# A change to a kernel

A Trainium2 kernel in raw Bass. Each change is traced through the code before it is run; then its result is given, and at the end why.

## The inputs

From the reference program:

~~~python
D_MODEL = 1024
BATCH = 1
SEQ = 256
DEPTH = 2
CTX_LEN = 256
GRID_W = 64
N_MIXERS = 2
N_LAYERS_A = (DEPTH + 1) // 2
N_LAYERS_B = DEPTH // 2
BRANCH_WIDTH = D_MODEL
DA_HEAD_DIM = 64
DA_HEADS = BRANCH_WIDTH // (2 * DA_HEAD_DIM)
DA_QK_WIDTH = DA_HEADS * 2 * DA_HEAD_DIM
DA_IN_WIDTH = 2 * DA_QK_WIDTH + 2 * BRANCH_WIDTH
GQ_HEAD_DIM = 128
GQ_HEADS = BRANCH_WIDTH // GQ_HEAD_DIM
GQ_KV_HEADS = 2
GQ_Q_WIDTH = GQ_HEADS * GQ_HEAD_DIM
GQ_KV_WIDTH = GQ_KV_HEADS * GQ_HEAD_DIM
GQ_IN_WIDTH = GQ_Q_WIDTH + 2 * GQ_KV_WIDTH + BRANCH_WIDTH
ROPE_THETA = 10000.0
Q_BLOCK = 128
NORM_EPS = 1e-6
DEPTH_2 = 1
CHUNK = 64
HEAD_DIM = 64
MIX_WIDTH = D_MODEL
A_WIDTH = MIX_WIDTH // 2
B_WIDTH = MIX_WIDTH - A_WIDTH
A_HEADS = A_WIDTH // HEAD_DIM
B_HEADS = B_WIDTH // HEAD_DIM
KV_LATENT = 128
IDX_HEADS = 4
IDX_DIM = 32
TOPK_MAX = 256
NUM_BUCKETS = 32
MAX_DISTANCE = 128
ROPE_BASE = 10000.0
RMS_EPS = 1e-6
GN_EPS = 1e-5
IN_WIDTH = sum(IN_SIZES)
_drawn_inputs = setup_inputs
def setup_inputs(seed=0):
    out = dict(first_inputs(seed))
    for name, value in second_inputs(seed + 1).items():
        if name != "x":
            out[name + "_2"] = value
    return out
def setup_inputs(seed=0):
    import zlib
    import numpy as np
    out = dict(_drawn_inputs(seed))
    spreads = {}
    factors = {'b_qk_g': 3.729,
     'q_norm_w_2': 8.0,
     'k_norm_w_2': 8.0,
     'kv_norm_w_2': 8.0,
     'rel_bias_2': 14.674,
     'ret_gn_w_2': 103.063,
     'ret_gn_b_2': 93.225,
     'norm2_w_2': 13.773}
    for name, (base, spread) in spreads.items():
        noise = np.random.default_rng([zlib.crc32(name.encode()), seed]).standard_normal(out[name].shape)
        drawn = base * np.exp(spread * noise) if base else spread * noise
        out[name] = __import__('jax').numpy.asarray(drawn.astype(out[name].dtype))
    for name, factor in factors.items():
        out[name] = (out[name] * factor).astype(out[name].dtype)
    return out
~~~

## The kernel

This version passes the check below. Parts that the changes do not touch are left out, as marked.

~~~python
import math
from contextlib import ExitStack
import concourse.bass as bass
from concourse import mybir
F32 = mybir.dt.float32
F32R = mybir.dt.float32r
ALU = mybir.AluOpType
ACTF = mybir.ActivationFunctionType
AX_X = mybir.AxisListType.X
P = 128
D = 1024
KT = D // P
XT = 2
NT = 4
COLS = 512
HALF_KT = 4
RING = 3
RAW = 6
HEADS = 8
# ... lines 20 to 29 left out
C_SILU, C_PRE, C_ADAB, C_KV, C_SUB, N_COLS = 0, 16, 32, 80, 81, 82
FIRST, SECOND = range(HALF_KT), range(HALF_KT, KT)
class Sequence:
    def __init__(self, moved):
        self.moved, self.count, self.last = moved, {}, None
    def note(self, ins, sem):
        self.count[sem.name] = self.count.get(sem.name, 0) + 1
        self.last = (sem, self.count[sem.name])
    def freed(self, ins, name):
        self.last = self.moved(name)
COLS_IN0 = [4, 0, 1, 2, 3, 5, 6, 7]
BY_FEATURES = range(1, 5)
BESIDE_IN0 = {(c, 3): ("ada1", c) for c in range(4)}
# ... lines 43 to 50 stand in the diff
        return [(stage, c, h) for h in range(2)]
    plan = []
    for c in range(8):
        plan += both("in0", c)
        for t in range(NT):
            if (c, t) in BESIDE_IN0:
                plan += both(*BESIDE_IN0[(c, t)])
        if c == 4:
            plan += both("ada0g", 1)
# ... lines 60 to 74 stand in the diff
    if stage.startswith("ada"):
        return [0]
    if stage == "out0":
        return [0, 1, 2, 3] if chunk else TILES0
# ... lines 79 to 81 left out
GATE1_BLOCKS = [(3, 1, 0)] + [(3, 1, k) for k in range(1, KT)] + [(4, t, k) for t in range(XT) for k in range(KT)]
# ... lines 83 to 87 left out
ASIDE = {("out1", 1, 1), ("in2", 1, 1), ("in2", 3, 1), ("out2", 0, 0), ("gu", 0, 0), ("down", 0, 0)}
# ... lines 89 to 95 left out
def banks_plan():
    order = {b: [] for b in range(8)}
    place = {}
    def put(name, bank):
        place[name] = (bank, len(order[bank]))
        order[bank].append(name)
# ... lines 102 to 105 left out
    def units(stage, chunks):
# ... lines 107 to 109 left out
    def norm(stage, ks=range(KT)):
# ... lines 111 to 125 left out
    for c in range(6):
        for t in range(NT):
# ... lines 128 to 131 left out
            if (c, t) in BESIDE_IN0:
                stage, part = BESIDE_IN0[(c, t)]
# ... lines 134 to 150 left out
    units("out0", range(1))
    for t in range(XT):
        gemm_unit("out0", 1, t)
        put(("out0", 1, XT + t), 6 + t)
    norm("norm1")
    units("in1", range(3))
# ... lines 157 to 174 stand in the diff
            put(("turn_o1", t, h), 4 - 2 * t + h)
    for c, t in BY_TILE:
        gemm_unit("out1", c, t)
# ... lines 178 to 183 left out
    units("in2", range(2, 6))
# ... lines 185 to 226 left out
def block_kernel(nc, a, out):
    loads = loads_plan()
    load_no = {key: n for n, key in enumerate(loads)}
# ... lines 230 to 233 left out
    with ctx:
        def sb(name, shape, dt=F32):
            return ctx.enter_context(nc.sbuf_tensor(name, shape, dt))
        def sem(name):
            return ctx.enter_context(nc.semaphore(name))
        with ExitStack() as parts:
            rest_k = parts.enter_context(nc.sbuf_tensor("rest_k", [P, HEADS, NT * P], F32R))
            act_hi = parts.enter_context(nc.sbuf_tensor("act_hi", [P, KT, NT * P], F32R))
            act_lo = parts.enter_context(nc.sbuf_tensor("act_lo", [P, KT, NT * P], F32R))
            w_lo = parts.enter_context(nc.sbuf_tensor("w_lo", [P, RAW, 2048], F32R))
            parts.enter_context(nc.sbuf_tensor("w_hi_place", [P, RING, 2048], F32R))
# ... lines 245 to 254 left out
        kT = sb("kT", [P, HEADS, NT * P])
# ... lines 256 to 263 left out
        cols = sb("cols", [P, P])
        silu_t = sc[0:16, 7, 0:256].rearrange("p (a n) -> p a n", a=2)
        cstat = sb("cstat", [P, KT, 32])
        sel = sb("sel", [P, 2, P])
        ones = sb("ones", [P, P], F32R)
# ... lines 269 to 285 left out
        gate1 = kT[:].rearrange("p h n -> p (h n)")[:, 3 * D:4 * D]
# ... lines 287 to 320 left out
        psum = ctx.enter_context(nc.psum_tensor("psum", [P, 8, COLS], F32))
        toep_dram = nc.dram_tensor("toep_scratch", (HEADS, COLS), F32, kind="Internal").ap()
        landed = [sem(f"raw_landed{i}") for i in range(RAW)]
# ... lines 324 to 328 left out
        s_v, s_a, s_g = sem("vector_seq"), sem("scalar_seq"), sem("pool_seq")
# ... lines 330 to 359 left out
        s_sumused, s_summed, s_sumsplit = sem("summed_half_used"), sem("gate_sum_ready"), sem("gate_sum_split")
# ... lines 361 to 365 left out
        def mod_rows(l, c):
            if l == 0:
                return mrow[:, c * COLS:(c + 1) * COLS]
            return sc[:, 5 + c % 2, :] if c < HALF_KT else mrow1g[:, (c - 4) * COLS:(c - 3) * COLS]
# ... lines 370 to 375 left out
        ss_post = {("out0", t): 12 + 2 * t for t in range(NT)}
        ss_post.update({("out1", t): 20 + 2 * t for t in range(XT)})
        ss_lat, ss_ka = 24, 26
        def half_src(stage, c, h):
            rows = slice(h * HALF_KT * P, (h + 1) * HALF_KT * P)
            def cut(w, lo, n):
# ... lines 382 to 387 stand in the diff
                return [cut(a["ada_w"][1], c * COLS, COLS)]
            if stage == "in0":
                return [cut(a["a_w_in"][0], COLS_IN0[c] * COLS, COLS)]
            if stage in ("out0", "out1"):
                return [cut(a["w_out"][int(stage[3])], c * COLS, COLS)]
            if stage == "in1":
                return [cut(a["b_w_in"][0], c * COLS, COLS)]
            if stage == "in2":
                return [cut(a["w_in_2"][0], *IN2[c])]
            if stage == "out2":
                return [cut(a["w_out_2"][0], c * COLS, COLS)]
            if stage == "gu":
                return [cut(a["w_gate_2"][0], c * FFN_COLS, FFN_COLS), cut(a["w_up_2"][0], c * FFN_COLS, FFN_COLS)]
# ... lines 401 to 433 left out
        def raw_view(n):
            return raw[:, n % RAW, 0:half_size(loads[n])].rearrange("p (k n) -> p k n", n=half_width(loads[n]))
# ... lines 436 to 441 left out
        for g, (stage, c, h) in enumerate(halves):
# ... lines 443 to 453 left out
        for g, key in enumerate(halves):
            slots.append(RING if key in ASIDE else in_ring % RING)
            in_ring += key not in ASIDE
            last = last_in.get(slots[g])
# ... lines 458 to 460 left out
        landed_at, n_landed = {}, [0] * RAW
        for n, (stage, c, h) in enumerate(loads):
            n_landed[n % RAW] += 32 if stage == "gu" else 16
# ... lines 464 to 471 stand in the diff
                firsts += 1
                emptied[n] = (s_adaused, firsts)
            else:
                b, at = place[(stage, c, 0)]
                emptied[n] = (full[b], at + 1)
# ... lines 477 to 496 left out
        def _(sp):
            def load(dst, src, s):
                sp.dma_start(dst, src).then_inc(s, 16)
            def stream(n):
                if n >= RAW:
                    sp.wait_ge(*emptied[n - RAW])
                dst = raw_view(n)
                parts = half_src(*loads[n])
                if len(parts) == 1:
                    sp.dma_start(dst, parts[0]).then_inc(landed[n % RAW], 16)
                else:
                    for i, part in enumerate(parts):
                        sp.dma_start(dst[:, :, i * FFN_COLS:(i + 1) * FFN_COLS], part).then_inc(landed[n % RAW], 16)
# ... lines 510 to 574 left out
        def bank_full(name):
            return full[place[name][0]]
# ... lines 577 to 581 left out
        def moved(name):
            b, n = place[name]
            return free[b], n + 1
# ... lines 585 to 591 left out
        def features0(n, s):
            h, tokens = n % HEADS, tile_cols(XT * s, XT)
            if n < HEADS:
                return round_q[:, h, tokens].rearrange("p (t n) -> p t n", t=XT), rest_steps[:, :, h, s, :], 0.125
            return [buf[:, h, tokens].rearrange("p (t n) -> p t n", t=XT) for buf in (round_k, rest_k)] + [1.0]
        def rotated0(n):
            return sc[:, 1, XT * P * (n % 2):XT * P * (n % 2 + 1)]
# ... lines 599 to 604 stand in the diff
            return rstd[:, n0:n0 + 1]
        def queries1(h, t):
            return [round_q[:, h, tile_cols(XT * rest + t)] for rest in range(2)]
        def keys1(h, cols1):
# ... lines 609 to 621 left out
        for stage, count in (("turn_o0", 8), ("norm1", 8), ("norm1c", 8), ("turn_o1", 4), ("norm2", 4),
                             ("turn_o2", 4), ("norm3", 4), ("hidden", 2 * FFN_STEPS)):
# ... lines 624 to 644 left out
        def _(pe):
# ... lines 646 to 664 left out
            def gemm_unit(stage, c, t, ks=range(KT)):
# ... lines 666 to 669 left out
                for k in ks:
                    h, kk = divmod(k, HALF_KT)
# ... lines 672 to 675 left out
                    hi, lo = hi_block(g0 + h, kk), lo_block(g0 + h, kk)
                    if stage == "in0" and c in BY_FEATURES:
# ... lines 678 to 682 left out
                        elif k == KT - 1:
                            mm.then_inc(bank_full(name), 1)
# ... lines 685 to 693 left out
                    elif k == KT - 1:
                        mm.then_inc(bank_full(name), 1)
            def ada_half(stage, c, h):
                name = (stage, c, 0)
                o = psum[:, place[name][0], :] if h else begin(name)
                if stage == "ada0":
                    n = 2 * c + h
                    pe.wait_ge(ada0_landed[n], 32)
                    w = ada0_bufs[n]
                else:
                    n = load_no[(stage, c, h)]
                    pe.wait_ge(landed[n % RAW], landed_at[n])
                    w = raw_view(n)
                for kk in range(HALF_KT):
                    mm = pe.matmul(o[32 * kk:32 * kk + 32, :], cstat[:, h * HALF_KT + kk, :], w[:, kk, :],
                                   start=(h == 0), stop=(h == 1))
                if h:
                    mm.then_inc(bank_full(name), 1)
                elif stage != "ada0":
                    mm.then_inc(s_adaused, 1)
            def mod_columns(l, c):
                rows = mod_rows(l, c)
                pe.wait_ge(*moved((f"ada{l}", c, 0)))
                name = (f"mod{l}", c)
                o = begin(name)
                for blk in range(HALF_KT):
                    mm = pe.matmul(o[:, 2 * blk:2 * blk + 2], rows[:, blk * P:(blk + 1) * P], sel[:, :, 0],
                                   start=True, stop=True)
                mm.then_inc(bank_full(name), 1)
# ... lines 723 to 731 stand in the diff
                hi, lo = gate_parts(s, c)
                pe.matmul(o, ones[:], hi, start=True, stop=False)
                pe.matmul(o, ones[:], lo, start=False, stop=True).then_inc(bank_full(name), 1)
            def norm(stage, ks=range(KT)):
# ... lines 736 to 740 left out
                if stage == "norm1c":
                    for k in ks:
# ... lines 743 to 746 left out
                        if k % 2:
                            mm.then_inc(bank_full(name), 1)
                    return
                for k in ks:
# ... lines 751 to 753 left out
                    mm.then_inc(bank_full((stage, k)), 1)
            def norm_tile(stage, t):
                pe.wait_ge(s_xn, xn_base[stage] + t + 1)
                for h in range(2):
# ... lines 758 to 761 left out
                    mm.then_inc(bank_full((stage, t, h)), 1)
            def to_feature(stage, tiles, src, parts=(0, 1)):
                for t in tiles:
                    pe.wait_ge(s_tok, tok_base[stage] + feature_no(stage, t) + 1)
                    for h in parts:
# ... lines 767 to 771 left out
                        mm.then_inc(bank_full((stage, t, h)), 1)
# ... lines 773 to 848 left out
            units = [(c, t) for c in range(6) for t in range(NT)]
# ... lines 850 to 861 left out
            def values0(p):
# ... lines 863 to 870 left out
                mm.then_inc(bank_full(("pv0", p)), 1)
            for p in range(NT * HEADS):
# ... lines 873 to 878 left out
                if p in (0, 8):
                    for t in range(NT):
                        pe.wait_ge(*moved(("in0", 5 * (p // 8), t)))
# ... lines 882 to 895 left out
            gemm_unit("out0", 1, 0)
            gemm_unit("out0", 1, 1)
            gemm_unit("out0", 1, 2, FIRST)
            gemm_unit("out0", 1, 3, FIRST)
            gemm_unit("out0", 1, 2, SECOND)
            norm("norm1", FIRST)
            gemm_unit("out0", 1, 3, SECOND)
            norm("norm1", SECOND)
            units = [(c, t) for c in range(3) for t in gemm_tiles("in1", c)]
            for n in range(len(units) + 2):
                if n < len(units):
                    gemm_unit("in1", *units[n])
                if n >= 2:
# ... lines 909 to 921 stand in the diff
            def scores1(p):
                t, h = divmod(p, HEADS)
                o = begin(("s1", p))
# ... lines 925 to 928 left out
                pe.matmul(o, q_lo, k_hi, start=False, stop=True).then_inc(bank_full(("s1", p)), 1)
            def values1(p):
                t, h = divmod(p, HEADS)
                pe.wait_ge(*moved(("t1", p)))
# ... lines 933 to 937 left out
                mm.then_inc(bank_full(("pv1", p)), 1)
# ... lines 939 to 942 left out
            for p in range(XT * HEADS):
                pe.wait_ge(*moved(("s1", p)))
                turn_probs(("t1", p), sc[:, p % 2, :], NT)
                for c, t, k in BESIDE_ATTENTION1.get(p, ()):
                    gemm_unit("in1", c, t, ks=range(k, k + 1))
                if p + 2 < XT * HEADS:
                    scores1(p + 2)
                values1(p)
# ... lines 951 to 956 stand in the diff
            gemm_unit("out1", 1, 1, FIRST)
            norm_tile("norm2", 0)
            gemm_unit("out1", 1, 1, SECOND)
# ... lines 960 to 962 left out
            pe.matmul(o[0:HEADS, :], relb[:], onehot, start=True, stop=True).then_inc(bank_full(("bias",)), 1)
# ... lines 964 to 969 left out
            for t in range(XT):
                pe.wait_ge(*moved(("in2", 0, t)))
# ... lines 972 to 974 left out
                mm.then_inc(bank_full(("turn_c", t)), 1)
            gemm_unit("in2", 1, 1, SECOND)
            for t in range(XT):
                pe.wait_ge(*moved(("turn_c", t)))
            def index_dots(t):
                for i in range(4):
# ... lines 981 to 983 left out
                    pe.matmul(o[:, 0:n], iqT[rows, tile_cols(t)], ikT[rows, 0:n], start=True, stop=True).then_inc(bank_full(("idx", t, i)), 1)
            index_dots(0)
            for t in range(XT):
                o = begin(("latent", t))
                pe.matmul(o[:, 0:P], cT[:, tile_cols(t)], w_ukv[:].rearrange("p a d -> p (a d)"),
                              start=True, stop=True).then_inc(bank_full(("latent", t)), 1)
# ... lines 990 to 992 left out
            for t in range(XT):
                pe.wait_ge(*moved(("in2", 1, t)))
# ... lines 995 to 1116 left out
            def down(j, tiles=range(XT)):
# ... lines 1118 to 1120 left out
                for t in tiles:
                    pe.wait_ge(*moved(("turn_h", j, t)))
                    for c in range(2):
                        w = slice(c * COLS, (c + 1) * COLS)
                        o = down_out[(t, c)]
                        for i in range(2):
                            k = 2 * (j % 2) + i
                            x_hi, x_lo = act_hi[:, k, tile_cols(XT + t)], act_lo[:, k, tile_cols(XT + t)]
                            hi, lo = hi_columns(g, i, c), lo_block(g, i)[:, w]
# ... lines 1130 to 1153 left out
        def _(act):
            seq = Sequence(moved)
            done_halves = [0]
            def split_through(g):
                while done_halves[0] <= min(g, len(halves) - 1):
# ... lines 1159 to 1163 left out
                    for hi, weights, _ in split_parts(n):
                        ins = act.activation(hi, weights, ACTF.Copy)
                    seq.note(ins.then_inc(s_whi, 1), s_whi)
                    done_halves[0] += 1
            def run_chunk(stage, c, unit, before_norm=False, ahead=4):
                g0 = half_no[(stage, c, 0)]
                tiles = gemm_tiles(stage, c)
                for t in tiles:
                    if t == tiles[-1] and not before_norm:
                        split_through(g0 + 3)
                    unit(c, t)
                if not before_norm:
                    split_through(g0 + ahead)
            def square_sum(name, src, dst_junk, accum=None):
                act.wait_ge(*seq.last)
                if accum is None:
                    ins = act.activation(dst_junk, src, ACTF.Square)
                else:
                    ins = act.activation(dst_junk, src, ACTF.Square, accum_out=accum)
# ... lines 1183 to 1198 left out
            def round_block(h, kk):
# ... lines 1200 to 1202 left out
                done = s_whi if kk == HALF_KT - 1 else s_blockhi
# ... lines 1204 to 1206 left out
            def to_feature(stage, tiles, parts=(0, 1)):
                for t in tiles:
                    act.wait_ge(*finished(features_used(stage, t)))
                    for h in parts:
# ... lines 1211 to 1213 left out
                        if stage == "turn_o0":
                            ins = act.activation(dst, ps, ACTF.Identity, scale=cols[:, C_SUB:C_SUB + 1], bias=zero[:])
                        else:
                            ins = act.activation(dst, ps, ACTF.Copy)
                        seq.note(ins.then_inc(s_h, 1), s_h)
            def move(dst, name, n=COLS, scale=1.0, wait_for=None):
                act.wait_ge(*finished(name))
                if wait_for:
                    act.wait_ge(*finished(wait_for))
                src = psum[0:dst.shape[0], place[name][0], 0:n]
                if len(dst.shape) == 3:
                    src = src.rearrange("p (k n) -> p k n", k=dst.shape[1])
                seq.freed(act.activation(dst, src, ACTF.Copy, scale=scale).then_inc(bank_free(name), 1), name)
# ... lines 1227 to 1281 left out
            def unit0(c, t):
# ... lines 1283 to 1290 left out
                if before in BESIDE_IN0:
                    stage, part = BESIDE_IN0[before]
# ... lines 1293 to 1305 left out
            def out0(p):
# ... lines 1307 to 1348 left out
            def out_unit(stage, c, t):
# ... lines 1350 to 1356 left out
                ins = act.activation(zbuf[:, NT - 1, 0:COLS] if c else sc[:, 7, :], ps, ACTF.Square, accum_out=ss[:, n0 + c:n0 + c + 1])
# ... lines 1358 to 1373 left out
            def modulated1(stage, k):
# ... lines 1375 to 1388 left out
                ins = act.activation(features1(stage, k), ps, ACTF.Identity, scale=scale, bias=bias)
                if s:
                    seq.note(ins.then_inc(s_modc, 1), s_modc)
                else:
                    seq.freed(ins.then_inc(bank_free(name), 1), name)
# ... lines 1394 to 1408 left out
            units1 = [(c, t) for c in range(3) for t in gemm_tiles("in1", c)]
# ... lines 1410 to 1416 left out
            def unit1(c, t):
                n = unit_no[(c, t)]
                if n >= 2:
                    move_turned1(("turn1", *units1[n - 2]))
                if (c, t) == (1, 1):
                    norm_square("norm1", 3, 3)
                name = ("in1", c, t)
                act.wait_ge(*finished(name))
                ps = psum[:, place[name][0], :]
                if n >= 2:
                    act.wait_ge(s_powin, pow_at[("qk1", *units1[n - 2])][0] + 1)
                w = 4 if c < 2 else 2
# ... lines 1429 to 1437 stand in the diff
                    normed1(3)
                for k in NORM_IN1.get((c, t), ()):
                    modulated1("norm1c", k)
            for c in range(3):
                run_chunk("in1", c, unit1, ahead=4 if c == 1 else 3)
            for u in units1[-2:]:
# ... lines 1444 to 1451 left out
            def round_piece(i):
# ... lines 1453 to 1455 left out
                if not i:
                    act.wait_ge(landed[load_no[halves[n]] % RAW], landed_at[load_no[halves[n]]])
                    if slot_free[n]:
                        act.wait_ge(*slot_free[n])
                ins = act.activation(hi, weights, ACTF.Copy)
                if i:
                    seq.note(ins.then_inc(s_whi, 1), s_whi)
                    done_halves[0] += 1
                else:
                    seq.note(ins.then_inc(s_a, 1), s_a)
            exp1(0)
            z_units1 = [(c, t) for c in (3, 4) for t in range(XT)]
            for p in range(XT * HEADS):
# ... lines 1469 to 1472 left out
                move(sc[:, 6 + p % 2, :], ("t1", p), wait_for=("pv1", p - 2) if p >= 2 else None)
# ... lines 1474 to 1559 left out
            def exp2(p):
                act.wait_ge(s_mx, (NT + XT) * HEADS + p + 1)
                n = sparse_keys(p // 4)
                for e in range(2):
                    v = sc[:, p % 2, n * e:n * e + n]
                    done = s_ex if e else s_a
# ... lines 1566 to 1660 left out
        def _(dve):
            seq = Sequence(moved)
            done_halves = [0]
            def split_through(g):
                while done_halves[0] <= min(g, len(halves) - 1):
                    n = done_halves[0]
                    dve.wait_ge(s_whi, n + 1)
                    for hi, weights, rest in split_parts(n):
                        ins = dve.tensor_tensor(rest, weights, hi.bitcast(F32), ALU.subtract)
                    seq.note(ins.then_inc(s_wlo, 1), s_wlo)
                    done_halves[0] += 1
            def run_chunk(stage, c, unit, before_norm=False, ahead=4):
                g0 = half_no[(stage, c, 0)]
                tiles = gemm_tiles(stage, c)
                for t in tiles:
                    if t == tiles[-1] and not before_norm:
                        split_through(g0 + 3)
                    unit(c, t)
                if not before_norm:
                    split_through(g0 + ahead)
            def split_piece(i):
# ... lines 1682 to 1689 left out
                ins = dve.tensor_tensor(rest, weights, hi.bitcast(F32), ALU.subtract)
# ... lines 1691 to 1716 left out
            def to_feature(stage, tiles, parts=(0, 1)):
                for t in tiles:
                    dve.wait_ge(*finished(features_used(stage, t)))
                    for h in parts:
# ... lines 1721 to 1724 left out
                        lo, hi = act_lo[:, r, tile_cols(t)], act_hi[:, r, tile_cols(t)].bitcast(F32)
                        if stage == "turn_o0":
                            ins = dve.scalar_tensor_tensor(out=lo, in0=ps, scalar=cols[:, C_SUB:C_SUB + 1], in1=hi,
                                                           op0=ALU.mult, op1=ALU.subtract)
                        else:
                            ins = dve.tensor_tensor(lo, ps, hi, ALU.subtract)
                        seq.freed(ins.then_inc(bank_free(name), 1), name)
            def rope(src, table, heads, half, dst, src_name=None, on_done=None):
# ... lines 1733 to 1745 left out
                ins = dve.tensor_tensor(tb[:, :, 1, :], x[:, :, 0, :], sins[1], ALU.mult)
# ... lines 1747 to 1775 left out
            seq.freed(dve.tensor_copy(cols[:, 16:N_COLS], psum[:, place[("cols",)][0], 16:N_COLS]).then_inc(bank_free(("cols",)), 1), ("cols",))
# ... lines 1777 to 1794 left out
            def first_sums(n):
# ... lines 1796 to 1799 left out
                for w in range(2):
                    b0 = C_ADAB + KT * w + 2 * n
                    b = cols[:, b0:b0 + 2].unsqueeze(2).broadcast_to((P, 2, 2))
                    ins = dve.tensor_tensor(mod[:, 0, 1 - w, r], ps[:, 2 * w:2 * w + 2], b, ALU.add)
# ... lines 1804 to 1826 left out
            def split_block(h, kk):
# ... lines 1828 to 1833 left out
                done = s_wlo if last else s_blocklo
# ... lines 1835 to 1860 left out
            def rest_x(n):
                hi, lo, scale = features0(n, 0)
# ... lines 1863 to 1866 left out
            def rotate0(n):
# ... lines 1868 to 1876 left out
                hi, lo, scale = features0(n, 1)
# ... lines 1878 to 1892 left out
            def gate_block(c, s, k):
                h, kk = divmod(k, HALF_KT)
# ... lines 1895 to 1901 left out
                value, total = cols[:, 8 * s + k:8 * s + k + 1], gate_sum(s, c)
                dve.wait_ge(*seq.last)
                if k:
                    ins = dve.scalar_tensor_tensor(out=total, in0=w, scalar=value, in1=total, op0=ALU.mult, op1=ALU.add)
                else:
                    ins = dve.tensor_scalar(total, w, value, None, ALU.mult)
                done = s_summed if k == KT - 1 else s_v
# ... lines 1909 to 1966 left out
            def gated(t, heads=range(HEADS)):
# ... lines 1968 to 1970 left out
                for h in heads:
                    z = gate_units[:, h // HALF_KT, t, tile_cols(h % HALF_KT)]
                    done = s_tok if h == HEADS - 1 else s_v
# ... lines 1974 to 2012 left out
            for c in range(2):
                for s in range(2):
                    hi, lo = gate_parts(s, c)
                    total = gate_sum(s, c)
                    seq.note(dve.tensor_scalar(hi, total, 1.0, None, ALU.mult).then_inc(s_v, 1), s_v)
                    dve.wait_ge(*seq.last)
                    seq.note(dve.tensor_tensor(lo, total, hi.bitcast(F32), ALU.subtract).then_inc(s_sumsplit, 1), s_sumsplit)
            dve.wait_ge(s_par1, 64)
            def gates1(c):
                nm = ("gate1", 0, c)
                r = slice(c * COLS, (c + 1) * COLS)
                dve.wait_ge(*finished(nm))
                seq.freed(dve.tensor_tensor(gate1[:, r], psum[:, place[nm][0], :], k_flat[:, D + c * COLS:D + (c + 1) * COLS],
                                            ALU.add).then_inc(bank_free(nm), 1), nm)
                dve.wait_ge(*seq.last)
                seq.note(dve.tensor_tensor(gate1[:, r], gate1[:, r], k_flat[:, 2 * D + c * COLS:2 * D + (c + 1) * COLS], ALU.mult)
                         .then_inc(s_v, 1), s_v)
            def gates0(c):
                r = slice(c * COLS, (c + 1) * COLS)
                dve.wait_ge(*finished(("gate0", 0, c)))
                dve.wait_ge(*finished(("gate0", 1, c)))
                for s in range(2):
                    nm = ("gate0", s, c)
                    seq.freed(dve.tensor_tensor(sc[:, 2 * c + s, :], psum[:, place[nm][0], :], k_flat[:, r],
                                                ALU.add).then_inc(bank_free(nm), 1), nm)
                for s in range(2):
# ... lines 2039 to 2044 stand in the diff
                seq.note(dve.tensor_tensor(y_tok[:, t, 0:COLS], y_tok[:, t, 0:COLS], gate[:, 0:COLS], ALU.mult).then_inc(s_v, 1), s_v)
            def post_mean(l, t):
                stage = f"out{l}"
                gate = gate1 if l else gate0[:, t // XT, :]
# ... lines 2049 to 2051 left out
                seq.note(dve.tensor_tensor(ss[:, n0:n0 + 1], ss[:, n0:n0 + 1], ss[:, n0 + 1:n0 + 2], ALU.add).then_inc(s_v, 1), s_v)
# ... lines 2053 to 2058 left out
            def residual(l, t):
# ... lines 2060 to 2062 left out
                seq.note(dve.scalar_tensor_tensor(out=xs[:, t, :], in0=y_tok[:, t, :], scalar=rs((f"post{l}", t)),
                                                   in1=xs[:, t, :], op0=ALU.mult, op1=ALU.add).then_inc(s_res, 1), s_res)
# ... lines 2065 to 2071 left out
            def lo1(stage, k):
                s = 0 if stage == "norm1" else 1
                r = slice(XT * P * s, XT * P * (s + 1))
                if stage == "norm1" and k % 2:
                    dve.wait_ge(s_h, h_base[stage] + k + 1)
                    seq.freed(dve.tensor_scalar(features1(stage, k), psum[:, place[(stage, k)][0], 0:XT * P], mod[:, 1, 0, k, s:s + 1],
                                                mod[:, 1, 1, k, s:s + 1], ALU.mult, ALU.add).then_inc(bank_free((stage, k)), 1), (stage, k))
                if s:
                    dve.wait_ge(s_modc, k + 1)
                else:
                    dve.wait_ge(*moved((stage, k)))
                seq.note(dve.tensor_tensor(act_lo[:, k, r], features1(stage, k), act_hi[:, k, r].bitcast(F32),
                                            ALU.subtract).then_inc(s_act, 1), s_act)
                if s and k % 2:
                    free_bank((stage, k // 2))
            gates0(0)
            run_chunk("out0", 0, lambda c, t: None)
            gates0(1)
# ... lines 2090 to 2096 stand in the diff
            for k in SECOND:
                lo1("norm1", k)
            post_mean(0, 2)
            residual(0, 2)
# ... lines 2101 to 2108 left out
            units1 = [(c, t) for c in range(3) for t in gemm_tiles("in1", c)]
            unit_no = {u: n for n, u in enumerate(units1)}
            def turned_rest1(n):
                name = ("turn1", *units1[n])
                c, t = units1[n]
                hi, lo, scale = turned1(c, t)
                dve.wait_ge(s_turnhi, n + 1)
                ps = psum[:, place[name][0], 0:COLS if c < 2 else 256].rearrange("p (k n) -> p k n", n=P)
                seq.freed(dve.scalar_tensor_tensor(out=lo, in0=ps, scalar=scale, in1=hi.bitcast(F32), op0=ALU.mult,
                                                   op1=ALU.subtract).then_inc(bank_free(name), 1), name)
            def unit1(c, t):
                rotate1(c, t)
                if unit_no[(c, t)] >= 2:
                    turned_rest1(unit_no[(c, t)] - 2)
            def rotate1(c, t):
# ... lines 2124 to 2131 left out
                seq.note(dve.tensor_reduce(ss[:, n0:n0 + w], sc[:, 5 + n % 2, 0:w * P].rearrange("p (h d) -> p h d", d=P),
                                            AX_X, ALU.add).then_inc(s_v, 1), s_v)
                dve.wait_ge(*seq.last)
                mean_power(key, ss[:, n0:n0 + w], w, 1.0 / P)
                nm = ("turn1", c, t)
                rot_free(nm)
                if c < 2:
                    rope(psum[:, place[name][0], :], (rope_q[:, 0, t], rope_q[:, 1, t]), w, 64, rot_buf(nm), name)
# ... lines 2140 to 2147 stand in the diff
                    for k in features[0:2]:
                        lo1("norm1c", k)
                    features = features[2:]
                r, buf = rs(key), sc[:, 5 + n % 2, w * P:2 * w * P] if t < XT else rot_buf(nm)
                dve.wait_ge(s_vals, t + 1)
                for h in range(w):
                    ins = dve.scalar_tensor_tensor(out=buf[:, tile_cols(h)], in0=psum[:, place[name][0], tile_cols(h)],
                                                   scalar=r[:, h:h + 1], in1=qk_g[:, 1, :],
                                                   op0=ALU.mult, op1=ALU.mult)
                    if h == w - 1:
                        seq.freed(ins.then_inc(bank_free(name), 1), name)
                    else:
                        seq.note(ins.then_inc(s_v, 1), s_v)
                while t and features:
                    lo1("norm1c", features.pop(0))
                if t < XT:
                    rope(buf, (rope_b[:, 0, t, :], rope_b[:, 1, t, :]), w, 64, rot_buf(nm))
                else:
# ... lines 2166 to 2176 stand in the diff
                if p >= 2:
                    dve.wait_ge(*moved(("s1", p - 2)))
                m = nmax[:, p % 2, 0:1]
# ... lines 2180 to 2182 left out
            def out1(p):
                t, h = divmod(p, HEADS)
# ... lines 2185 to 2187 left out
            def gated1(t, h0, h1, done):
                dve.wait_ge(*seq.last)
                z = zbuf[:, t, h0 * P:h1 * P].rearrange("p (h d) -> p h d", d=P)
                seq.note(dve.scalar_tensor_tensor(out=z, in0=qT[:, h0:h1, tile_cols(t)], scalar=0.5, in1=z,
                                                   op0=ALU.mult, op1=ALU.mult).then_inc(done, 1), done)
            dve.wait_ge(*seq.last)
            max1(0)
            for p in range(XT * HEADS):
                if p + 1 < XT * HEADS:
                    max1(p + 1)
                dve.wait_ge(*moved(("s1", p)))
                dve.wait_ge(*seq.last)
                seq.note(dve.reciprocal(rinv[:, p % 2, 0:1], rsum[:, p % 2, 0:1]).then_inc(s_rinv, 1), s_rinv)
                if p:
# ... lines 2202 to 2207 stand in the diff
                if p == 11:
                    gated1(0, 0, HEADS // 2, s_v)
                if p == 12:
# ... lines 2211 to 2216 left out
            out1(XT * HEADS - 1)
            gated1(1, HEADS // 2, HEADS, s_tok)
            def split():
                split_through(done_halves[0])
# ... lines 2221 to 2227 stand in the diff
            dve.wait_ge(s_gain2, 16)
            normed("norm2", 0, gain2)
            split()
# ... lines 2231 to 2246 left out
            def query_means(t):
                squares(("qa", t))
                n0 = 120 + 8 * t
                seq.note(dve.tensor_reduce(ss[:, n0:n0 + 8], sc[:, 5 + t, :].rearrange("p (h d) -> p h d", d=64),
                                            AX_X, ALU.add).then_inc(s_v, 1), s_v)
# ... lines 2252 to 2326 left out
            def logits(p):
                t, hp = divmod(p, 4)
                n = sparse_keys(t)
                buf = sc[:, p % 2, 0:2 * n]
# ... lines 2331 to 2344 left out
            def out2(p):
# ... lines 2346 to 2510 left out
def _constants():
# ... lines 2512 to 2514 left out
    sel = np.zeros((P, 2, P), f)
# ... lines 2516 to 2519 left out
    rows, cols = tok // 64, tok % 64
# ... lines 2521 to 2549 left out
def kernel(**inputs):
# ... lines 2551 to 2559 left out
    for key, v in arrays.items():
        args[key[3:]] = nc.dram_tensor(key, v.shape, mybir.dt.from_np(v.dtype), kind="ExternalInput").ap()
# ... lines 2562 to 2565 left out
~~~

## The check

Each version is built for the chip and then run in the instruction-level simulator with its race detector on. The run must end, and the outputs must be finite and agree with the reference within bounds. A version can fail by a data race, a semaphore race, a deadlock, NaN or inf, wrong values, a read of memory that it has not written, or a refusal by the build. The simulator fills memory that was never written with NaN and refuses most reads of bytes that still belong to an earlier tile. The race detector takes semaphore waits and drains, with what follows from them, as order. Queue order serves between TensorE's matmuls and transposes, except in the row-tile case below; on another engine it does not order a compute instruction's write after an earlier compute instruction's read, whatever the distance. It also counts as data races, when nothing orders them, two engines on one PSUM bank and 32-partition quadrant, reads included; two matmuls from different row tiles of one tiling mode into one bank and quadrant; and two Pool instructions in which different Q7 cores both read or both write the same 16 partitions, the cores being counted from each operand's start partition. A wait on an engine's compute instruction covers its earlier compute instructions. Most reads of SBUF or PSUM bytes last written under another tensor's name are refused, padding included.

## Change 1, to the kernel above

~~~diff
--- before.py
+++ after.py
@@ -43,8 +43,7 @@
 COLUMNS_IN0 = {(c + 1, 1): c for c in range(4)}
 SUMMED_IN0 = {(1 + k // NT, k % NT): [(0, k)] for k in range(KT)}
 SUMMED_IN0.update({(4, 1): [(1, 0), (1, 1)], (5, 0): [(1, 2), (1, 3), (1, 4)], (5, 1): [(1, 5), (1, 6), (1, 7)]})
-BESIDE_IN1 = {(0, 0): 4, (1, 1): 5}
-GATE_IN1 = {(1, 0): 0, (2, 2): 1}
+SUMMED_BESIDE1 = {1: range(4, 5), 2: range(5, 6), 3: range(6, 7), 8: range(7, 8)}
 NORM_IN1 = {(2, 0): range(0, 4), (2, 1): range(4, 8)}
 def loads_plan():
     def both(stage, c):
@@ -60,15 +59,15 @@
     for stage, chunks in (("out0", 2), ("in1", 5), ("out1", 2), ("in2", 6), ("out2", 2)):
         for c in range(chunks):
             plan += both(stage, c)
-            if stage == "in1" and c < 2:
-                plan += both("ada1", 4 + c)
+            if (stage, c) in (("out0", 1), ("in1", 2)):
+                plan += both("ada1g", int(stage == "in1"))
     for j in range(FFN_STEPS):
         plan += [("gu", j, 0), ("gu", j, 1)]
         if j > 0:
             plan.append(("down", j - 1, 0))
     plan.append(("down", FFN_STEPS - 1, 0))
     return plan
-GEMM_CHUNKS = {"ada0": 4, "in0": 8, "ada0g": 2, "ada1": 6, "out0": 2, "in1": 5, "out1": 2, "in2": 6, "out2": 2}
+GEMM_CHUNKS = {"ada0": 4, "in0": 8, "ada0g": 2, "ada1": 4, "ada1g": 2, "out0": 2, "in1": 5, "out1": 2, "in2": 6, "out2": 2}
 def sparse_keys(t):
     return (t + 1) * P
 def gemm_tiles(stage, chunk):
@@ -157,18 +156,16 @@
     for c in range(2):
         for t in gemm_tiles("in1", c):
             put(("turn1", c, t), 2 + t)
-    for c in range(2):
-        put(("ada1", 4 + c, 0), 6 + c)
-    put(("gate1", 0, 0), 6)
     for pair in range(HALF_KT):
         put(("norm1c", pair), 4 + pair)
     for t in gemm_tiles("in1", 2):
         put(("turn1", 2, t), 2 + t)
-    put(("gate1", 0, 1), 7)
     for p in range(XT * HEADS):
         put(("s1", p), 2 + p % 2)
         put(("t1", p), 6)
         put(("pv1", p), 7)
+    for c in range(2):
+        put(("gate1", 0, c), 6 + c)
     units("in1", range(3, 5))
     for t in range(XT):
         for h in range(2):
@@ -382,6 +379,8 @@
                 return w[rows, lo:lo + n].rearrange("(k p) n -> p k n", p=P)
             if stage == "ada0g":
                 return [cut(a["ada_w"][0], (4 + c) * COLS, COLS)]
+            if stage == "ada1g":
+                return [cut(a["ada_w"][1], (4 + c) * COLS, COLS)]
             if stage == "ada0":
                 return [cut(a["ada_w"][0], D * w + 2 * P * c, 2 * P) for w in range(2)]
             if stage == "ada1":
@@ -464,8 +463,8 @@
             landed_at[n] = n_landed[n % RAW]
         emptied, firsts = {}, 0
         for n, (stage, c, h) in enumerate(loads):
-            if stage == "ada0g":
-                emptied[n] = (s_sumused, h + 1)
+            if stage in ("ada0g", "ada1g"):
+                emptied[n] = (s_sumused, h + 1 if stage == "ada0g" else 2 * c + h + 3)
             elif not stage.startswith("ada"):
                 emptied[n] = released[half_no[(stage, c, h)]]
             elif h == 0:
@@ -599,6 +598,10 @@
         def gate_parts(s, c):
             n = 2 * (2 * c + s)
             return [round_q[:, n + i, :] for i in range(2)]
+        def gate_parts1(c):
+            return [buf[:, 2 * c:2 * c + 2, XT * P:] for buf in (act_hi, act_lo)]
+        def gate_sum1(c):
+            return gate1[:, c * COLS:(c + 1) * COLS]
         def query_rstd(p):
             t, h = divmod(p, HEADS)
             n0 = pow_at[("qk1", h // 4, t)][1] + h % 4
@@ -723,9 +726,12 @@
             def gate_row(l, s, c):
                 name = (f"gate{l}", s, c)
                 if l:
-                    pe.wait_ge(*moved(("ada1", 4 + c, 0)))
+                    pe.wait_ge(s_sumsplit, 2 * XT + c + 1)
                     o = begin(name)
-                    pe.matmul(o, sel[:, s, :], mod_rows(1, 4 + c), start=True, stop=True).then_inc(bank_full(name), 1)
+                    hi, lo = gate_parts1(c)
+                    o2 = o.rearrange("p (a n) -> p a n", a=2)
+                    pe.matmul(o2, ones[:], hi, start=True, stop=False)
+                    pe.matmul(o2, ones[:], lo, start=False, stop=True).then_inc(bank_full(name), 1)
                     return
                 pe.wait_ge(s_sumsplit, 2 * c + s + 1)
                 o = begin(name)
@@ -909,13 +915,8 @@
                     turn(("turn1", *units[n - 2]), 4 if units[n - 2][0] < 2 else 2)
                 if n == len(units):
                     gemm_unit("in1", 3, 0, ks=range(0, 5))
-                if n < len(units) and units[n] in BESIDE_IN1:
-                    for h in range(2):
-                        ada_half("ada1", BESIDE_IN1[units[n]], h)
                 if n < len(units) and units[n] in NORM_IN1:
                     norm("norm1c", NORM_IN1[units[n]])
-                if n < len(units) and units[n] in GATE_IN1:
-                    gate_row(1, 0, GATE_IN1[units[n]])
             gemm_unit("in1", 3, 0, ks=range(5, 7))
             for c, t in units:
                 pe.wait_ge(*moved(("turn1", c, t)))
@@ -951,6 +952,8 @@
                 if p == 13:
                     to_feature("turn_o1", [0], zbuf)
             gemm_unit("out1", 0, 0)
+            for c in range(2):
+                gate_row(1, 0, c)
             to_feature("turn_o1", [1], zbuf)
             gemm_unit("out1", 1, 0)
             gemm_unit("out1", 0, 1)
@@ -1429,9 +1432,6 @@
                 square_sum(("qk1", c, t), ps[:, 0:w * P], sc[:, 5 + n % 2, 0:w * P])
                 if c == 2:
                     seq.note(act.activation(vbuf[:, t, 0:256], ps[:, 256:512], ACTF.Copy).then_inc(s_vals, 1), s_vals)
-                if n and units1[n - 1] in BESIDE_IN1:
-                    part = BESIDE_IN1[units1[n - 1]]
-                    move(mod_rows(1, part), ("ada1", part, 0))
                 if (c, t) == (0, 0):
                     normed1(2)
                 elif (c, t) == (1, 1):
@@ -2039,6 +2039,29 @@
                     dve.wait_ge(*seq.last)
                     seq.note(dve.tensor_tensor(gate0[:, s, r], sc[:, 2 * c + s, :], k_flat[:, 3 * D + c * COLS:3 * D + (c + 1) * COLS],
                                                ALU.mult).then_inc(s_v, 1), s_v)
+            def gate_block1(c, k):
+                h, kk = divmod(k, HALF_KT)
+                n = load_no[("ada1g", c, h)]
+                if kk == 0:
+                    dve.wait_ge(landed[n % RAW], landed_at[n])
+                w, value, total = raw_view(n)[:, kk, :], cols[:, k:k + 1], gate_sum1(c)
+                dve.wait_ge(*seq.last)
+                done = s_sumused if kk == HALF_KT - 1 else s_v
+                if k:
+                    ins = dve.scalar_tensor_tensor(out=total, in0=w, scalar=value, in1=total, op0=ALU.mult, op1=ALU.add)
+                else:
+                    ins = dve.tensor_scalar(total, w, value, None, ALU.mult)
+                seq.note(ins.then_inc(done, 1), done)
+            def gate_hi1(c):
+                dve.wait_ge(*seq.last)
+                hi = gate_parts1(c)[0]
+                total = gate_sum1(c).rearrange("p (a n) -> p a n", a=2)
+                seq.note(dve.tensor_scalar(hi, total, 1.0, None, ALU.mult).then_inc(s_v, 1), s_v)
+            def gate_rest1(c):
+                dve.wait_ge(*seq.last)
+                hi, lo = gate_parts1(c)
+                total = gate_sum1(c).rearrange("p (a n) -> p a n", a=2)
+                seq.note(dve.tensor_tensor(lo, total, hi.bitcast(F32), ALU.subtract).then_inc(s_sumsplit, 1), s_sumsplit)
             def post_scale(l, t):
                 gate = gate1 if l else gate0[:, t // XT, :]
                 dve.wait_ge(*moved((f"out{l}", 0, t)))
@@ -2090,7 +2113,10 @@
             for t in range(XT):
                 post_mean(0, t)
                 residual(0, t)
+                gate_block1(0, t)
                 norm_mean("norm1", t)
+            for k in range(2, KT):
+                gate_block1(0, k)
             for k in FIRST:
                 lo1("norm1", k)
             split_through(half_no[("in1", 0, 0)] + 1)
@@ -2140,8 +2166,6 @@
                     if (c, t) == (0, 1):
                         post_mean(0, 3)
                         residual(0, 3)
-                    elif (c, t) == (1, 1):
-                        gates1(0)
                     return
                 features = list(NORM_IN1.get((c, t), ()))
                 if t:
@@ -2166,11 +2190,16 @@
                     seq.note(dve.memset(ss[0:1, 255:256], 0.0).then_inc(s_rot, 1), s_rot)
                 for k in features:
                     lo1("norm1c", k)
+            def unit1_summed(c, t):
+                unit1(c, t)
+                if (c, t) == (2, XT):
+                    for k in range(3):
+                        gate_block1(1, k)
             for c in range(3):
-                run_chunk("in1", c, unit1, ahead=4 if c == 1 else 3)
+                run_chunk("in1", c, unit1_summed, ahead=4 if c == 1 else 3)
             for n in (-2, -1):
                 turned_rest1(len(units1) + n)
-            gates1(1)
+            gate_block1(1, 3)
             def max1(p):
                 dve.wait_ge(*finished(("s1", p)))
                 b = place[("s1", p)][0]
@@ -2202,6 +2231,15 @@
                     out1(p - 1)
                 if p in RESTS_BESIDE1:
                     split_piece(RESTS_BESIDE1[p])
+                for k in SUMMED_BESIDE1.get(p, ()):
+                    gate_block1(1, k)
+                if p == 9:
+                    gate_hi1(0)
+                elif p == 10:
+                    gate_rest1(0)
+                elif p == 12:
+                    gate_hi1(1)
+                    gate_rest1(1)
                 if p in GATED_BESIDE1:
                     c, t = GATED_BESIDE1[p]
                     gate_z(zbuf[:, t, (c - 3) * COLS:(c - 2) * COLS], ("in1", c, t))
@@ -2221,7 +2259,9 @@
             split()
             split()
             to_feature("turn_o1", [1])
+            gates1(0)
             post_scale(1, 0)
+            gates1(1)
             post_mean(1, 0)
             residual(1, 0)
             norm_mean("norm2", 0)
~~~

### Trace

1. The diff, hunk by hunk.
- Tables: `BESIDE_IN1` and `GATE_IN1` go; `SUMMED_BESIDE1 = {1:4, 2:5, 3:6, 8:7}` arrives.
- `loads_plan`: `("ada1", 4)` and `("ada1", 5)` go; `("ada1g", 0)` follows out0 chunk 1 and `("ada1g", 1)` follows in1 chunk 2. `GEMM_CHUNKS` follows suit.
- `banks_plan`: the ada1 4/5 entries go; `gate1` moves to banks 6 and 7 after all t1/pv1 entries.
- `half_src`: an `ada1g` cut. `emptied`: `s_sumused` values 3 to 6.
- `gate_parts1` (act_hi/act_lo), `gate_sum1` (gate1).
- `gate_row` for l=1: wait on `s_sumsplit` 5 or 6, two `ones` matmuls.
- PE: in1-side ada/gate calls removed; gate rows issued after `gemm_unit("out1", 0, 0)`.
- ACT: the ada1 `move` removed.
- DVE: `gate_block1`, `gate_hi1`, `gate_rest1` added; calls in out0, in1 and attention 1; `gates1(0)` and `gates1(1)` moved beside `post_scale(1, 0)`.

2. Source data. The old part 4+c read columns (4+c)*512 of `ada_w[1]`; the new cut reads the same. `value = cols[:, k:k + 1]` is the s=0 silu column (C_SILU = 0, `8 * s + k` in `gate_block`), and the old row was also s=0. `ones` summed over partitions gives the dot product. The values agree.

3. Stream ring of 6. From out0 the loads run: out0 00 01 10 11, ada1g 00 01, in1 00 01 10 11 20 21, ada1g 10 11, in1 30 31 40 41, out1 00 01. in1 20 waits for ada1g 00, `s_sumused` >= 3, incremented by `gate_block1(0, 3)` before in1 starts. in1 21 waits for 4, from k=7. out1 00 waits for 5, from `gate_block1(1, 3)` just before attention. out1 01 waits for 6, from p=8.
Could a DVE split piece before p=8 need out1 01? With RING = 3 and only `("out1", 1, 1)` aside among these, out1 01 sits three ring halves after in1 40, which PE uses through `(4, t, k)` near the end of `GATE1_BLOCKS`. Rounding it so early does not fit that ring, so no cycle shows. `RESTS_BESIDE1` itself is left out.

4. The `s_sumused` count. The ada0g form `h + 1` implies two earlier increments, so 2*c + h + 3 continues as 3, 4, 5, 6. The lines that make and note the earlier two are left out; whether `Sequence.count` starts at 2 here cannot be settled from the print.

5. Does accumulation in gate1 clobber something live? `gates0` reads `k_flat[:, 3*D + c*COLS...]`, the layer-0 factor, and gate1 is kT's flat 3D:4D. The definition of `k_flat` is left out; if it is kT flat, these overlap. `gates0(0)` and `gates0(1)` come earlier on DVE, and `gate_block1` executes `dve.wait_ge(*seq.last)` before writing. That completion wait covers the earlier reads, and repeats between successive blocks, so the running total is ordered too.

6. The split buffers. `buf[:, 2*c:2*c + 2, XT*P:]` is [P, 2, 256] at token columns 256:512, k 0-1 for c=0 and 2-3 for c=1. The known users are the norm1c features for in1 chunk 2. At p=9 DVE has waited on `finished(("s1", p))`, a PE completion after those matmuls. in1 chunks 3 and 4 and turn_o1 use tiles 0 and 1, columns 0:256. Other users during attention are in left-out lines. The shapes match `total` rearranged (2, 256); hi is rounded into F32R by `tensor_scalar`, as in the layer-0 code.

7. Split semaphore and PE. Layer 0 gives four `s_sumsplit` increments (2 c by 2 s). `gate_rest1(0)` at p=10 makes 5, `gate_rest1(1)` at p=12 makes 6. PE waits for `2 * XT + c + 1` = 5, 6. The two matmuls accumulate in one bank, start then stop, 512 fp32 columns: one 2 KiB bank. `begin(name)` sits behind pv1/t1 in banks 6 and 7. These close.

8. The moved `gates1`. Its first write goes over gate1[:, r], which `gate_rest1(c)` read. The chain read → `s_sumsplit` → PE matmul → `finished(nm)` orders that. Then `dve.wait_ge(*seq.last)` separates the add from the multiply. The multiply is noted on `s_v`: `seq.note(dve.tensor_tensor(gate1[:, r], gate1[:, r], ..., ALU.mult).then_inc(s_v, 1), s_v)`. Nothing after it inside `gates1` waits.

9. What comes next on DVE? The new order is `to_feature("turn_o1", [1])`, `gates1(0)`, `post_scale(1, 0)`, `gates1(1)`, `post_mean(1, 0)`. `post_scale` is printed whole: `gate = gate1 ...`, `dve.wait_ge(*moved((f"out{l}", 0, t)))`, then `dve.tensor_tensor(y_tok[:, t, 0:COLS], y_tok[:, t, 0:COLS], gate[:, 0:COLS], ALU.mult)`.
Its only wait is on the bank release of ("out1", 0, 0), which comes from evacuating that PSUM unit. Could that wait imply the multiply of `gates1(0)`? The out1 (0, 0) matmuls are issued on PE before the gate rows, so their evacuation stands upstream of `gates1(0)` and cannot depend on its final multiply.
So DVE writes gate1[:, 0:512] and the very next DVE compute instruction reads those 512 columns, with no wait on the `s_v` count just noted. The Trainium skill's VectorE page states that the automatic DRAIN after each op does not make a same-engine read-after-write safe: a consumer straight behind can read the writer's tail stale. An intervening compute op, which the page found to remove staleness on silicon, is absent too.

10. Was the pair ordered before? Formerly `gates1(0)` ran at in1 (1, 1) and `gates1(1)` after in1; each attention trip then executed `dve.wait_ge(*seq.last)` before `reciprocal`. Those waits covered gate1 long before `post_scale(1, 0)`. The move removed them from between writer and reader. In layer 0, `gates0(1)` has `dve.wait_ge(*seq.last)` before its multiplies, which covers `gates0(0)`.

11. Remaining places. The second pair, `gates1(1)` then `post_mean(1, 0)`, touches gate1[:, 512:]; lines of `post_mean` are left out, so it stays open. The reads of `k_flat[:, D:3D]` now fall after attention 1; no printed line overwrites them, though buffer aliases are unseen. Removing the ada1 move and the PE ada halves leaves no printed wait on ("ada1", 4 or 5, 0).

12. Weighing. Step 9 needs no particular schedule: writer and reader are adjacent on DVE and no semaphore connects them, so the race detector should report the pair on gate1. The unresolved points in steps 3, 4, 6 and 11 rest on left-out lines and rank below. The forecast is a data race on gate1 between the multiply of `gates1(0)` and the read in `post_scale(1, 0)`.

Verdict before the run: it fails with a data race (chance of passing: 6 in 100).

### Result

The version failed with a data race.

~~~text
RaceCondition: Single-core race (core 0)
READ(kT) without proper synchronization with prior op WRITE(kT) which is DVE instruction #684, but this READ is only synchronized with DVE instructions through #683.
Prior Instruction I-7952 : DVE TensorTensor wait:S[bank6_free]>=65 out=[dt.float32@kT_set+3072:[[4096, 128], [1, 512]]] in=[dt.float32@kT_set+3072:[[4096, 128], [1, 512]], dt.float32@kT_set+2048:[[4096, 128], [1, 512]]] op=AluOpType.mult  update:S[vector_seq]++1
Current Instruction I-7954 : DVE TensorTensor wait:S[bank0_free]>=17 out=[dt.float32@vbuf_set:[[4096, 128], [1, 512]]] in=[dt.float32@vbuf_set:[[4096, 128], [1, 512]], dt.float32@kT_set+3072:[[4096, 128], [1, 512]]] op=AluOpType.mult  update:S[vector_seq]++1
~~~

## Trying a fix

Step 9 found this fault. I-7952 is the multiply of `gates1(0)`, DVE #684, writing kT+3072 (`gate1[:, 0:512]`); I-7954, the `post_scale(1, 0)` read, is ordered only through #683. A closing wait in `gates1` also serves `gates1(1)` before `post_mean(1, 0)`.

~~~diff
--- before.py
+++ after.py
@@ -2028,4 +2028,5 @@
                 seq.note(dve.tensor_tensor(gate1[:, r], gate1[:, r], k_flat[:, 2 * D + c * COLS:2 * D + (c + 1) * COLS], ALU.mult)
                          .then_inc(s_v, 1), s_v)
+                dve.wait_ge(*seq.last)
             def gates0(c):
                 r = slice(c * COLS, (c + 1) * COLS)
~~~

The added wait names the `s_v` count of the multiply, so each half of `gate1` is complete before DVE issues the next reader. It adds no increment and no memory, and it waits only on an instruction already issued by the same engine, so it brings no deadlock. What remains is a later fault hidden by this one, such as an unseen alias of `kT` or of the split buffers. A pass is likely. Chance of passing: 85 in 100.

The patched version passed the check.

The run confirms that the closing wait orders the multiply before its reader; the patched version was not run on a chip. It cures the fault and keeps the whole change. No run tested whether `gates1(1)` needs the wait, and the lines of `post_mean` that may already hold one, 2049 to 2051 and 2053 to 2058, are left out.

## Why change 1 failed

The deciding rule is in the check: order comes from semaphore waits and drains, and an earlier place in the DVE queue does not give it. The Trainium skill's VectorE page agrees. Before the change, the attention loop's waits protected the pair.

Chip harm is unclear. The page measured stale `[P,1]` scalars and a read of a tile's tail straight behind its writer, whereas this read walks all 512 columns from the start.

The trace in hindsight. Steps 8 and 9 decided it, with the right pair. Step 9's "cannot depend" was firmer than the print: the evacuation in `out_unit` is mostly left out, and matmuls issued earlier do not by themselves fix when the bank is released. The run confirmed that this wait did not cover the multiply.

Step 5's doubt is settled: the write's second input is `kT_set+2048`, that is 2 * 1024, so `k_flat` is `kT` flat. Steps 3, 4, 6 and 11 rested partly on left-out lines; apart from the second pair of step 11, the patched version passed without touching them, so no fault there fails the check. The second pair of step 11 stayed open because of `post_mean`; the patch adds the wait after `gates1(1)` too, so its pass does not show whether that pair was ordered without it.

To carry over. When a change moves a producer closer to its reader on one engine other than TensorE, check that a wait on the producer's last instruction or on a later compute instruction of that engine, direct or through another engine's waits, or a drain, still stands between them; waits that formerly lay between them may no longer do so.
